# A change to a kernel

A Trainium2 kernel in raw Bass. Each change is traced through the code before it is run; then its result is given, and at the end why.

## The inputs

From the reference program:

~~~python
D_MODEL = 1024
BATCH = 1
SEQ = 1024
DEPTH = 2
GRID_W = 64
CTX_LEN = 256
HEAD_DIM = 64
GROUP_HEADS = 4
GROUP_WIDTH = GROUP_HEADS * HEAD_DIM
N_MIXERS = 4
MIX_WIDTH = N_MIXERS * GROUP_WIDTH
KV_HEADS = 2
KV_GROUPS = GROUP_HEADS // KV_HEADS
KV_WIDTH = KV_HEADS * HEAD_DIM
GDN_CONV = 3
GDN_CHUNK = 64
HGRN_CHUNK = 16
Q_BLOCK = 128
WINDOW = 128
ROPE_THETA = 10000.0
D_FF = 2816
FFN_CONV = 3
N_MOD = 6
EPS = 1e-6
NEG = -1e30
F32 = jnp.float32
IN_SIZES = (
    3 * GROUP_WIDTH,
    GROUP_WIDTH,
    2 * GROUP_HEADS,
    2 * GROUP_HEADS,
    GROUP_WIDTH,
    2 * KV_WIDTH,
    GROUP_WIDTH,
    2 * KV_WIDTH,
    GROUP_WIDTH,
    2 * GROUP_WIDTH,
    GROUP_WIDTH,
    GROUP_WIDTH,
)
IN_WIDTH = sum(IN_SIZES)
kernel_name = 'hybrid_parallel_heads_dit_block'
_drawn_inputs = setup_inputs
def setup_inputs(seed: int = 0) -> dict:
    key = jax.random.key(seed)
    ks = jax.random.split(key, 25)
    def normal(k, shape, scale):
        return jax.random.normal(k, shape, F32) * scale
    def gain(k, shape):
        return 1.0 + 0.05 * jax.random.normal(k, shape, F32)
    dt = jnp.exp(jax.random.uniform(ks[14], (DEPTH, 2, GROUP_HEADS), F32, math.log(1e-3), math.log(1e-1)))
    return {
        'x': normal(ks[0], (BATCH, SEQ, D_MODEL), 1.0),
        'c': normal(ks[1], (BATCH, D_MODEL), 1.0),
        'ctx': normal(ks[2], (BATCH, CTX_LEN, D_MODEL), 1.0),
        'c_ctx': normal(ks[3], (D_MODEL,), 1.0),
        'ada_w': normal(ks[4], (DEPTH, D_MODEL, N_MOD * D_MODEL), D_MODEL ** -0.5),
        'ada_b': normal(ks[5], (DEPTH, N_MOD * D_MODEL), 0.02),
        'norm_pre_mix': gain(ks[6], (DEPTH, D_MODEL)),
        'norm_post_mix': gain(ks[7], (DEPTH, D_MODEL)),
        'norm_pre_ffn': gain(ks[8], (DEPTH, D_MODEL)),
        'norm_post_ffn': gain(ks[9], (DEPTH, D_MODEL)),
        'w_in': normal(ks[10], (DEPTH, D_MODEL, IN_WIDTH), D_MODEL ** -0.5),
        'w_out': normal(ks[11], (DEPTH, MIX_WIDTH, D_MODEL), MIX_WIDTH ** -0.5),
        'gdn_conv_w': normal(ks[12], (DEPTH, GDN_CONV, 3 * GROUP_WIDTH), GDN_CONV ** -0.5),
        'gdn_a_log': jnp.log(jax.random.uniform(ks[13], (DEPTH, 2, GROUP_HEADS), F32, 1.0, 16.0)),
        'gdn_dt_bias': dt + jnp.log(-jnp.expm1(-dt)),
        'gdn_norm': gain(ks[15], (DEPTH, HEAD_DIM)),
        'attn_q_norm': gain(ks[16], (DEPTH, HEAD_DIM)),
        'attn_k_norm': gain(ks[17], (DEPTH, HEAD_DIM)),
        'swa_sink': normal(ks[18], (DEPTH, GROUP_HEADS), 0.5),
        'hgrn_lb_raw': normal(ks[19], (DEPTH, 2, GROUP_WIDTH), 0.5),
        'hgrn_norm': gain(ks[20], (DEPTH, HEAD_DIM)),
        'ffn_w_up': normal(ks[21], (DEPTH, D_MODEL, 2 * D_FF), D_MODEL ** -0.5),
        'ffn_conv_w': normal(ks[22], (DEPTH, FFN_CONV, 2 * D_FF), FFN_CONV ** -0.5),
        'ffn_conv_b': normal(ks[23], (DEPTH, 2 * D_FF), 0.02),
        'ffn_w_down': normal(ks[24], (DEPTH, D_FF, D_MODEL), D_FF ** -0.5),
    }
def setup_inputs(seed=0):
    import zlib
    import numpy as np
    out = dict(_drawn_inputs(seed))
    spreads = {}
    factors = {'gdn_norm': 2.953,
     'attn_q_norm': 8.0,
     'attn_k_norm': 8.0,
     'swa_sink': 59.076,
     'hgrn_lb_raw': 7.213,
     'hgrn_norm': 2.904,
     'ffn_conv_b': 4.096}
    for name, (base, spread) in spreads.items():
        noise = np.random.default_rng([zlib.crc32(name.encode()), seed]).standard_normal(out[name].shape)
        drawn = base * np.exp(spread * noise) if base else spread * noise
        out[name] = jnp.asarray(drawn.astype(out[name].dtype))
    for name, factor in factors.items():
        out[name] = (out[name] * factor).astype(out[name].dtype)
    return out
~~~

## The kernel

This version passes the check below. Parts that the changes do not touch are left out, as marked.

~~~python
from contextlib import ExitStack
import numpy as np
import concourse.bass as bass
from concourse import mybir
ALU = mybir.AluOpType
ACT = mybir.ActivationFunctionType
F32 = mybir.dt.float32
F32R = mybir.dt.float32r
U32 = mybir.dt.uint32
BF16 = mybir.dt.bfloat16
AX_X = mybir.AxisListType.X
P = 128
D_MODEL = 1024
SEQ = 1024
CTX = 256
T = SEQ + CTX
DEPTH = 2
HD = 64
H = 4
KD = D_MODEL // P
NT = T // P
# ... lines 22 to 29 left out
T_HF, T_HI, T_BK, T_BV, T_CK, T_CV, T_GK, T_GV, T_GQ, T_Z, T_BQ, T_CQ, T_HQ, T_HG, T_BETA = (
# ... lines 31 to 68 left out
C_SIN = C_COS + SEQ
NC = C_SIN + SEQ
N_BASE = C_EYE
N_MIX = C_BAND
SEGS = ((0, 512), (512, 512), (1024, 256))
def constants():
# ... lines 75 to 96 left out
    pos = np.arange(SEQ)
# ... lines 98 to 100 left out
    c[:, C_COS:C_COS + SEQ] = np.cos(ang.astype(np.float64))[:, pair].T
    c[:, C_SIN:C_SIN + SEQ] = np.sin(ang.astype(np.float64))[:, pair].T * np.where(i % 2, 1, -1)[:, None]
    return c
class Chip:
# ... lines 105 to 113 left out
    def sb(self, stack, name, shape, dt=F32, side=None):
        return stack.enter_context(self.nc.sbuf_tensor(f"{name}_{self.count}", shape, dt, side=side))
# ... lines 116 to 119 left out
    def banks(self, stack, name, n):
        return stack.enter_context(self.nc.psum_tensor(f"{name}_{self.count}", [P, n * 512], F32))
    def sem(self, stack, name):
        return stack.enter_context(self.nc.semaphore(f"{name}_{self.count}"))
    def sems(self, stack, name, n):
        return [self.sem(stack, f"{name}{i}") for i in range(n)]
    def mark(self, name):
        if name not in self.lent:
            if len(self.lent) == len(self.marks):
                self.marks.append(Mark(self.sem(self.whole, f"mark{len(self.marks)}")))
# ... lines 130 to 143 left out
        self.sem, self.base = sem, 0
    def at(self, n):
        return self.base + n
# ... lines 147 to 217 left out
def token_parts(n):
    return [(0, SEQ, 0)] + ([(SEQ, n, 1)] if n > SEQ else [])
# ... lines 220 to 226 left out
class Norm:
    def __init__(self, k, st, n, m_shift, m_scale, sq, acc, r, ps, spill=None, ada=None):
# ... lines 229 to 254 left out
    def scalar(self, act, between):
# ... lines 256 to 263 left out
        else:
# ... lines 265 to 277 left out
            for i, place in enumerate(self.ada_sums):
                ins = act.activation(self.ada_rows[:, i, :], place, ACT.Copy)
# ... lines 280 to 361 left out
        for lo, w in SEGS:
# ... lines 363 to 373 left out
    def ada_products(self, pe, first, last):
        if first == 0:
            pe.wait_ge(self.cond_done.sem, self.cond_done.at(1))
        for i in range(first, last):
            pe.wait_ge(self.ada_in[i].sem, self.ada_in[i].at(16))
            for c, place in enumerate(self.ada_sums):
                mm = pe.matmul(place, self.k.cond[:, i, :], self.ada_place(i)[:, c * 512:(c + 1) * 512],
# ... lines 381 to 394 left out
def input_projection_phase(k, a, layer):
    with k.phase() as st:
# ... lines 397 to 401 left out
        ps = [k.banks(st, f"ps{s}", 3) for s in range(2)]
# ... lines 403 to 408 left out
        n_own = SEQ if layer == DEPTH - 1 else T
# ... lines 410 to 417 left out
        if layer == 0:
            early = k.h[:, :, :].rearrange("p t n -> p (t n)").rearrange("p (i c) -> p i c", c=2 * D_MODEL)
            late = ada_w[:, :, :, :].rearrange("p s n c -> p s (n c)")
            extra = k.banks(st, "ada_sums", 2)
# ... lines 422 to 599 left out
def conv_parts(n):
    return [(0, SEQ)] + ([(SEQ, n)] if n > SEQ else [])
def gate_phase(k, o, oT_tile, z_tile, gain_col, n, ahead=None):
    with k.phase() as st:
# ... lines 604 to 607 left out
        ps = [k.banks(st, f"ps{s}", 3) for s in range(2)]
        z_in, sq_done, sum_done, ln_done, root_done, gain_done, gated_done, closed = (
            k.mark(m) for m in "z_in sq_done sum_done ln_done root_done gain_done gated_done closed".split())
        with k.nc.Block() as block:
# ... lines 612 to 629 left out
            def _(pe):
                for s in range(2):
                    pe.wait_ge(sq_done.sem, sq_done.at(s + 1))
                    for lo, w in SEGS[0:2 if n == SEQ else 3]:
# ... lines 634 to 651 left out
def chunk_of(d, i):
    return (i + NT - CTX // P) % NT if d == 0 else NT - 1 - i
def gdn_rows_phase(k, qkv, bg):
    with k.phase() as st:
        sq = k.sb(st, "sq", [P, 4, T])
        ps = [k.banks(st, f"ps{s}", 3) for s in range(2)]
# ... lines 658 to 746 left out
def gdn_mixer_phase(k, qkv, bg_rows, out, with_ctx):
    with k.phase() as st:
# ... lines 749 to 759 left out
        last = [bg_rows[:, 2 * P * d:2 * P * (d + 1)].rearrange("q (r a f) -> q r a f", r=2, a=2) for d in range(2)]
# ... lines 761 to 769 left out
        after = k.sb(st, "after", [P, 2, NT, H])
# ... lines 771 to 777 left out
        L = [k.banks(st, f"lv{d}", 2) for d in range(2)]
        KK = k.banks(st, "kk", 2)
        DT = k.banks(st, "dt", 1)
        O = k.banks(st, "o", 1)
        both = range(2)
# ... lines 783 to 820 left out
        def wants(c):
            return with_ctx or c < SEQ // P
# ... lines 823 to 846 left out
        with k.nc.Block() as block:
            @block.tensor
            def _(pe):
                def prologue():
# ... lines 851 to 854 left out
                    for n in range(batches):
                        place = ring[n % 5]
# ... lines 857 to 861 left out
                        if n < 5:
                            for e in range(4):
                                c, a = 2 * n + e // 2, e % 2
                                mm = pe.transpose(place[:, e * P:(e + 1) * P], qkv[:, 2 + a, c * P:(c + 1) * P],
                                                  k.const(C_IDENT))
                        else:
                            src = 4 if n < 10 else 2
                            for e in range(8):
                                c, r, a = 2 * (n % 5) + e // 4, e // 2 % 2, e % 2
                                for p in both:
                                    mm = pe.matmul(place[half[p], e * HD:(e + 1) * HD], qkv[half[p], src + a, toks(c, r)],
# ... lines 873 to 1051 left out
                def outputs_from_state(b, s):
# ... lines 1053 to 1057 left out
                    for d in both:
# ... lines 1059 to 1067 left out
                        for a in both:
                            for p in both:
                                at = 2 * P * d + P * a + HD * r
                                mm = pe.matmul(O[half[p], at:at + HD], state[half[p], d, a, :],
                                               qd[d][b % 2][half[p], a, HD * r:HD * (r + 1)],
                                               start=(fresh and a == 0), stop=False, skip_group_check=True)
                        mm.then_inc(o_begun[d].sem, 1)
                        fresh = False
                def outputs_from_chunk(b, s, d):
# ... lines 1077 to 1085 left out
                    for a in both:
                        for p in both:
                            at = 2 * P * d + P * a + HD * r
                            mm = pe.matmul(O[half[p], at:at + HD], vn[d][half[r], p, a, :],
                                           attn[d][b % 3][half[r], 2 * a + p, :], start=False, stop=True,
                                           skip_group_check=True)
# ... lines 1092 to 1152 left out
            def _(act):
                def prologue():
# ... lines 1155 to 1161 left out
                    for n in range(0, batches, 2):
                        act.wait_ge(turns_made.sem, turns_made.at(n + 1))
                        place = (ktok, vpar, kpar)[n // 5]
                        where = place[:, 2 * (n % 5):2 * (n % 5) + 2]
# ... lines 1166 to 1249 left out
            def _(dve):
                def prologue():
# ... lines 1252 to 1260 left out
                    for n in range(1, batches, 2):
                        dve.wait_ge(turns_made.sem, turns_made.at(n + 1))
                        place = (ktok, vpar, kpar)[n // 5]
                        where = place[:, 2 * (n % 5):2 * (n % 5) + 2]
# ... lines 1265 to 1277 left out
                def scores(f, d):
# ... lines 1279 to 1319 left out
                def new_state(b, s):
# ... lines 1321 to 1323 left out
                    for d in both:
                        r = order(d, s)
                        end = HD * r + (HD - 1 if d == 0 else 0)
                        dve.wait_ge(z_done[d].sem, z_done[d].at(2 * b + s + 1))
                        for a in both:
                            at = 512 * r + HD * a
                            ins = dve.scalar_tensor_tensor(state[:, d, a, :], state[:, d, a, :],
                                                           ecum[b % 2][:, d, a, end:end + 1], KK[:, at:at + HD],
                                                           ALU.mult, ALU.add)
                        ins.then_inc(state_done[d].sem, 1)
                def outputs(b):
# ... lines 1335 to 1339 left out
                    for d in both:
                        c = block_of(d, b)
                        place = out[:, :, c * P:(c + 1) * P]
                        dve.tensor_tensor(place, O[:, 2 * P * d:2 * P * (d + 1)].rearrange("q (a t) -> q a t", a=2), place,
                                          ALU.add).then_inc(o_added.sem, 1)
                prologue()
                for n in range(-1, steps + 3):
# ... lines 1347 to 1369 left out
                    scores(f, 0)
                    similarities(f, 1)
                    product_level(i, 4, 0)
                    scores(f, 1)
# ... lines 1374 to 1493 left out
def gdn_group(k, a, layer, with_ctx):
# ... lines 1495 to 1502 left out
    gate_phase(k, k.oT[:, 0:2, :], 0, T_Z, V_GNORM, T if with_ctx else SEQ, first_out_tile)
def hgrn_mixer_phase(k, o, with_ctx):
    with k.phase() as st:
# ... lines 1506 to 1519 left out
        pairs = [k.banks(st, f"pair{s}", 2) for s in range(3)]
        turned = [k.banks(st, f"turn{s}", 1) for s in range(2)]
        both = range(2)
        half = [slice(0, HD), slice(HD, P)]
        blocks = NT if with_ctx else SEQ // P
        n = blocks * P
        groups = [(0, 5), (5, blocks - 5)]
# ... lines 1527 to 1598 left out
        def widest_block(a, g, r, x):
# ... lines 1600 to 1602 left out
            keys = slice(HD * r + 32 * x, HD * r + 32 * x + 32)
            cols = slice(32 * (1 - x), 32 * (1 - x) + 32)
            return attn[keys, a, :, c0:c0 + w, cols], src[keys, :, :, cols]
        with k.nc.Block() as block:
# ... lines 1607 to 1618 left out
            def _(act):
# ... lines 1620 to 1624 left out
                def turns(first, place):
                    for g in range(3):
# ... lines 1627 to 1629 left out
                        act.activation(place[:, 4 * g:4 * g + w, :],
# ... lines 1631 to 1678 left out
            def _(dve):
# ... lines 1680 to 1704 left out
                def scale_queries(a, l, g):
                    first, last = 10 * g, min(10 * g + 10, 2 * blocks)
# ... lines 1707 to 1744 left out
                def output(a, g):
                    c0, w = groups[g]
                    dve.wait_ge(out_done.sem, out_done.at(2 * a + g + 1))
                    place = o[:, a, c0 * P:(c0 + w) * P].rearrange("q (c r m) -> q r c m", r=2, m=HD)
                    src = place_of("out", a, g)[:, :].rearrange("q (r y) -> q r y", r=2)[:, :, 0:w * HD]\
                        .rearrange("q r (c m) -> q r c m", m=HD)
                    dve.tensor_tensor(place, place, src, ALU.add).then_inc(out_added.sem, 1)
# ... lines 1752 to 1828 left out
            def _(pe):
# ... lines 1830 to 1834 left out
                def diagonal(a):
                    pe.wait_ge(diag_in.sem, diag_in.at(2 * a + 2))
                    for e, (lo, w) in enumerate(widths):
                        place = take_place("diag", a, e)
                        for at in range(0, w, 512):
                            m = min(512, w - at)
                            mm = pe.matmul(place[:, at:at + m], k.const(C_BLK), o[:, a, lo + at:lo + at + m],
                                           start=True, stop=True)
                        mm.then_inc(diag_done.sem, 1)
                def level(a, l):
                    for g, (c0, w) in enumerate(groups):
                        place = take_place("lv", a, l, g)
# ... lines 1847 to 1851 left out
                        for c in range(c0, c0 + w):
                            for r, p in ((0, 0), (1, 1), (1, 0), (0, 1)):
                                at = 512 * p + HD * (c - c0)
                                mm = pe.matmul(place[half[r], at:at + HD], faced_keys[half[p], c * P + HD * r:c * P + HD * (r + 1)],
# ... lines 1856 to 1868 left out
                def keys(a, d):
# ... lines 1870 to 1882 left out
                def within_chunks(a, g):
                    c0, w = groups[g]
                    place = take_place("out", a, g)
                    wait_read(pe, "lv", a, PAIRS - 2, 1)
                    wait_read(pe, "lv", a, PAIRS - 1, 1)
                    for c in range(c0, c0 + w):
                        for r in both:
                            for p in both:
                                at = 512 * r + HD * (c - c0)
                                mm = pe.matmul(place[half[p], at:at + HD], vt[half[r], a, c, half[p]],
                                               attn[half[r], a, p, c, :], start=(c == c0), stop=False,
                                               skip_group_check=True)
                    mm.then_inc(chunk_part.sem, 1)
                def from_states(a, g, d, last):
                    c0, w = groups[g]
                    place = place_of("out", a, g)
# ... lines 1899 to 1902 left out
                    for c in range(c0, c0 + w):
                        for r in both:
                            for p in both:
                                at = 512 * r + HD * (c - c0)
                                mm = pe.matmul(place[half[p], at:at + HD], states[a][half[p], d, when(d, c, r), :],
                                               queries_of(a, d)[half[p], 2 * c + r, :],
                                               start=False, stop=last, skip_group_check=True)
# ... lines 1910 to 1925 left out
                for d in both:
                    keys(0, d)
# ... lines 1928 to 1938 left out
                for d in both:
                    keys(1, d)
# ... lines 1941 to 1960 left out
def hgrn_group(k, with_ctx, ahead):
    with k.phase() as st:
        o = k.sb(st, "mixed_h", [P, 1, 2, T])
        hgrn_mixer_phase(k, o[:, 0], with_ctx)
        gate_phase(k, o[:, 0], 6, T_HG, V_HNORM, T if with_ctx else SEQ, ahead)
# ... lines 1966 to 1973 left out
class RowsAhead:
    def __init__(self, k, tiles, x, swapped, v):
        self.k, self.tiles, self.x, self.swapped, self.v = k, tiles, x, swapped, v
    def load(self, eng):
        k = self.k
        for j in range(3):
            rows = k.rows[self.tiles[j]]
            eng.dma_start(self.x[j], rows).then_inc(k.x_ahead[j].sem, 16)
            for e in range(2):
                eng.dma_start(self.swapped[j][e:P:2, 0:SEQ], rows[1 - e:P:2, 0:SEQ]).then_inc(k.swapped_ahead[j].sem, 16)
# ... lines 1984 to 1991 left out
def attention_rows_phase(k, rows, normed, extra, QA, QB, KA, KB, VO):
    with k.phase() as st:
        squares = k.sb(st, "squares", [P, 3, T]) if normed else None
        ps = [k.banks(st, f"ps{s}", 3) for s in range(2)]
# ... lines 1996 to 2002 left out
        cos, sin = k.table[:, 3 * P:3 * P + SEQ], k.table[:, 3 * P + SEQ:]
# ... lines 2004 to 2008 left out
        with k.nc.Block() as block:
            @block.sync
            def _(sp):
                if normed:
                    rows.load_values(sp)
                for g in range(2):
                    sp.wait_ge(hi_done.sem, hi_done.at(1 + g))
                    sp.dma_start(KB[own_rows[g], g, :].bitcast(F32), KA[own_rows[g], g, :].bitcast(F32)).then_inc(dup_in.sem, 16)
                for e in range(2):
                    for g in range(2):
                        sp.wait_ge(hi_done.sem, hi_done.at(3 + 2 * e + g))
                        sp.dma_start(QA[far_rows[g], 2 * g + e, :].bitcast(F32),
                                     QA[own_rows[g], 2 * g + e, :].bitcast(F32)).then_inc(dup_in.sem, 16)
                sp.wait_ge(dup_in.sem, dup_in.at(6 * 16))
            @block.scalar
            def _(act):
# ... lines 2025 to 2051 left out
                for g in range(2):
                    act.activation(KA[own_rows[g], g, :], x[0][own_rows[g], :], ACT.Copy).then_inc(hi_done.sem, 1)
                for e in range(2):
                    act.wait_ge(ready.sem, ready.at(2 + e))
                    for g in range(2):
                        act.activation(QA[own_rows[g], 2 * g + e, :], x[1 + e][own_rows[g], :], ACT.Copy)\
# ... lines 2058 to 2061 left out
            def _(dve):
                def partner(j):
                    dve.wait_ge(k.table_ahead.sem, k.table_ahead.at(16))
                    dve.wait_ge(k.swapped_ahead[j].sem, k.swapped_ahead[j].at(32))
                    if normed:
                        dve.scalar_tensor_tensor(swapped[j][:, 0:SEQ], swapped[j][:, 0:SEQ], k.vec(swapped_gains[j]), sin,
                                                 ALU.mult, ALU.mult).then_inc(sin_done.sem, 1)
                    else:
                        dve.tensor_tensor(swapped[j][:, 0:SEQ], swapped[j][:, 0:SEQ], sin, ALU.mult).then_inc(sin_done.sem, 1)
                def plain(j):
                    dve.wait_ge(k.x_ahead[j].sem, k.x_ahead[j].at(16))
                    dve.tensor_tensor(x[j][:, 0:SEQ], x[j][:, 0:SEQ], cos, ALU.mult).then_inc(cos_done.sem, 1)
                def itself(j):
                    dve.wait_ge(sq_done.sem, sq_done.at(j + 1))
                    dve.scalar_tensor_tensor(x[j][:, 0:SEQ], x[j][:, 0:SEQ], k.vec(gains[j]), cos, ALU.mult, ALU.mult)\
                        .then_inc(cos_done.sem, 1)
                    dve.tensor_scalar(x[j][:, SEQ:T], x[j][:, SEQ:T], k.vec(gains[j]), None, ALU.mult).then_inc(context_done.sem, 1)
                def together(j):
                    dve.wait_ge(sin_done.sem, sin_done.at(j + 1))
                    dve.wait_ge(cos_done.sem, cos_done.at(j + 1))
                    dve.tensor_tensor(x[j][:, 0:SEQ], x[j][:, 0:SEQ], swapped[j][:, 0:SEQ], ALU.add).then_inc(added.sem, 1)
# ... lines 2083 to 2087 left out
                def rest_of_keys():
                    for g in range(2):
                        dve.wait_ge(hi_done.sem, hi_done.at(g + 1))
                        dve.tensor_tensor(KA[far_rows[g], g, :], x[0][own_rows[g], :],
                                          KA[own_rows[g], g, :].bitcast(F32), ALU.subtract).then_inc(lo_dve.sem, 1)
                def rest_of_queries(e):
                    for g in range(2):
                        dve.wait_ge(hi_done.sem, hi_done.at(3 + 2 * e + g))
                        dve.tensor_tensor(QB[own_rows[g], 2 * g + e, :], x[1 + e][own_rows[g], :],
                                          QA[own_rows[g], 2 * g + e, :].bitcast(F32), ALU.subtract).then_inc(lo_dve.sem, 1)
# ... lines 2098 to 2122 left out
            def _(pool):
                def zero_queries(g):
                    return pool.memset(QB[far_rows[g], 2 * g:2 * g + 2, :].bitcast(F32), 0.0)
                if normed:
                    pool.memset(VO[:, :, :, HD:P], 1.0).then_inc(zero_done.sem, 1)
                    for g in range(2):
# ... lines 2129 to 2132 left out
                        pool.memset(KB[far_rows[g], g, :].bitcast(F32), 0.0).then_inc(zero_done.sem, 1)
                        pool.wait_ge(zero_done.sem, zero_done.at(4 * g + 3))
                        pool.memset(KB[one:one + 1, g, :].bitcast(F32), 1.0).then_inc(zero_done.sem, 1)
                        pool.wait_ge(zero_done.sem, zero_done.at(4 * g + 4))
                        pool.memset(KB[one + 32:one + 33, g, :].bitcast(F32), 1.0).then_inc(zero_done.sem, 1)
# ... lines 2138 to 2168 left out
class Queries:
    def __init__(self, g, heads, first, width, units, maxima):
        self.g, self.heads, self.first, self.width = g, heads, first, width
        self.units, self.maxima = units, maxima
def query_blocks(window, with_ctx):
    near_ctx = SEQ // P
    blocks = []
    for b in range(2):
        for h in range(H):
            q0 = 512 * b
            if not window:
                units = [[(j, h, q0, 512, 0, 0, ())] for j in (8, 9, 0, 1, 2, 3, 4, 5, 6, 7)]
                maxima = [(h, q0 + P * i, [(lo, n, lo) for lo, n in SEGS], (), 0, T) for i in range(4)]
            else:
                units = [[(near_ctx + j, h, q0, 512, 0, 0, ())] for j in range(2)]
                def piece(key, at):
                    lo, hi = max(key - 1, 4 * b), min(key + 1, 4 * b + 3)
                    bands = tuple((at + P * (c - lo), 2 if key < c else 1) for c in range(lo, hi + 1) if c != key)
                    return (key, h, P * lo, P * (hi + 1 - lo), at, P * (lo - 4 * b), bands)
                if b == 0:
                    units += [[piece(1, 0), piece(4, 384)], [piece(0, 0), piece(3, 256)], [piece(2, 0)]]
                else:
                    units += [[piece(6, 0), piece(3, 384)], [piece(7, 0), piece(4, 256)], [piece(5, 0)]]
# ... lines 2192 to 2205 stand in the diff
    with k.phase() as st:
        masks = k.sb(st, "masks", [P, 3, P], F32R)
        prob = k.sb(st, "prob", [P, 3, 512])
        negm = k.sb(st, "negm", [P, 3, 4])
        share = k.sb(st, "share", [HD, 2, 512])
# ... lines 2211 to 2218 stand in the diff
        masks_in, s1_done, max_done, neg_done, mrow_done, mhi_done, mlo_done, sink_done, s2_done, prob_done, \
            pv_done, den_done, share_done, out_done = (k.mark(n) for n in names)
        blocks = query_blocks(window, with_ctx)
        count = len(blocks)
# ... lines 2223 to 2234 stand in the diff
                here = []
            return here
        def rows_after(n, i):
            if n + 1 >= count:
                return False
            if window:
                return i == min(1, len(blocks[n].units) - 2)
            return i == (7 if n < 7 else 4 if n == 7 else 0)
        with k.nc.Block() as block:
            @block.sync
            def _(sp):
                if ahead is not None:
                    ahead.load(sp)
                    ahead.load_values(sp)
            @block.tensor
            def _(pe):
# ... lines 2251 to 2266 stand in the diff
                    pe.wait_ge(neg_done.sem, neg_done.at(n + 1))
                    if n:
                        pe.wait_ge(mlo_done.sem, mlo_done.at(n))
                    if n and window:
                        pe.wait_ge(sink_done.sem, sink_done.at(n))
                    for p in range(4):
                        mm = pe.matmul(mrow[far[g]:far[g] + HD, p * P:(p + 1) * P],
                                       negm[:, n % 3, p:p + 1].to_broadcast([P, HD]), k.const(C_IDENT),
                                       start=True, stop=True)
                    mm.then_inc(mrow_done.sem, 1)
                def products(n, i):
                    g, u = blocks[n].g, first_unit[n] + i
                    if i == 0:
                        pe.wait_ge(mlo_done.sem, mlo_done.at(n + 1))
                    if u >= 2:
                        pe.wait_ge(prob_done.sem, prob_done.at(u - 1))
                    for key, h, q, w, at, out, bands in blocks[n].units[i]:
                        cols = slice(key * P, (key + 1) * P)
                        pe.matmul(turned[u % 2][:, at:at + w], KA[:, g, cols], QA[:, h, q:q + w],
                                  start=True, stop=False)
                        mm = pe.matmul(turned[u % 2][:, at:at + w], KB[:, g, cols], QB[:, h, q:q + w],
                                       start=False, stop=True)
                        for b_at, which in bands:
                            mm = pe.matmul(turned[u % 2][:, b_at:b_at + P], masks[:, 0, :], masks[:, which, :],
                                           start=False, stop=True, skip_group_check=True)
                    mm.then_inc(s2_done.sem, 1)
                def values(n, i):
# ... lines 2294 to 2299 stand in the diff
                                       start=(i == 0 and e == 0), stop=(i == len(blocks[n].units) - 1),
                                       skip_group_check=True)
                    mm.then_inc(pv_done.sem, 1)
# ... lines 2303 to 2312 stand in the diff
                    for i in range(last + 1):
                        if i < last:
                            products(n, i + 1)
                        elif n + 1 < count:
                            products(n + 1, 0)
                        values(n, i)
                        for m, p in maxima_after(n, i):
                            maximum(m, p)
                        if rows_after(n, i):
                            max_rows(n + 1)
            @block.scalar
            def _(act):
                def exponential(n, i):
                    u = first_unit[n] + i
                    w = sum(piece[3] for piece in blocks[n].units[i])
# ... lines 2328 to 2332 left out
                def rows(n):
                    b = blocks[n]
                    o = far[b.g]
                    act.wait_ge(mrow_done.sem, mrow_done.at(n + 1))
                    place = QB[o:o + HD, b.heads[0]:b.heads[0] + len(b.heads), b.first:b.first + b.width]
                    act.activation(place, mrow[o:o + HD, 0:512].rearrange("p (a f) -> p a f", f=b.width), ACT.Copy)\
                        .then_inc(mhi_done.sem, 1)
                    if window:
                        if n >= 3:
                            act.wait_ge(den_done.sem, den_done.at(n - 2))
                        for e, h in enumerate(b.heads):
                            at = slice(e * b.width, (e + 1) * b.width)
                            ins = act.activation(sinks[HD:P, n % 3, at], mrow[o:o + HD, at], ACT.Exp,
                                                 scale=scale, bias=k.vecs[o:o + HD, V_SINK + h:V_SINK + h + 1])
                        ins.then_inc(sink_done.sem, 1)
                def inverse(n):
                    if window:
                        act.wait_ge(den_done.sem, den_done.at(n + 1))
                        sums = share[:, n % 2, :]
                    else:
# ... lines 2353 to 2355 left out
                        sums = outs[n % 2][HD:P, 0:512]
# ... lines 2357 to 2360 left out
                act.activation(masks[:, 0, :], k.const(C_IDENT), ACT.Copy)
                act.activation(masks[:, 1:3, :],
# ... lines 2363 to 2366 left out
                for n in range(count):
                    last = len(blocks[n].units) - 1
                    for i in range(last + 1):
                        if i < last:
                            exponential(n, i + 1)
                        elif n + 1 < count:
                            exponential(n + 1, 0)
                        if rows_after(n, i):
                            rows(n + 1)
                        if n and i == 0:
                            inverse(n - 1)
                inverse(count - 1)
            @block.vector
            def _(dve):
                def maximum(n, p):
                    lo, hi = blocks[n].maxima[p][4:6]
# ... lines 2383 to 2389 stand in the diff
                        heads = blocks[n].heads
                        if window:
                            for e, h in enumerate(heads):
                                part = negm[:, n % 3, 2 * e:2 * e + 4 // len(heads)]
                                last = dve.tensor_scalar(part, part, k.sink[:, h:h + 1], None, ALU.min)
                            last.then_inc(neg_done.sem, 1)
                        else:
                            dve.sem_inc(neg_done.sem, 1)
                def rows(n):
                    b = blocks[n]
                    o = far[b.g]
                    place = QB[o + 32:o + HD, b.heads[0]:b.heads[0] + len(b.heads), b.first:b.first + b.width]
                    dve.wait_ge(mhi_done.sem, mhi_done.at(n + 1))
                    if window:
                        dve.wait_ge(sink_done.sem, sink_done.at(n + 1))
                    dve.tensor_tensor(place, mrow[o + 32:o + HD, 0:512].rearrange("p (a f) -> p a f", f=b.width),
                                      place.bitcast(F32), ALU.subtract).then_inc(mlo_done.sem, 1)
                def denominator(n):
                    if window:
                        dve.wait_ge(pv_done.sem, pv_done.at(first_unit[n + 1]))
                        dve.wait_ge(sink_done.sem, sink_done.at(n + 1))
                        dve.tensor_tensor(share[:, n % 2, :], outs[n % 2][HD:P, 0:512], sinks[HD:P, n % 3, :],
                                          ALU.add).then_inc(den_done.sem, 1)
                def output(n):
                    b = blocks[n]
                    dve.wait_ge(share_done.sem, share_done.at(n + 1))
                    for e, h in enumerate(b.heads):
                        at = slice(e * b.width, (e + 1) * b.width)
                        ins = dve.tensor_tensor(
                            k.oT[HD * (h % 2):HD * (h % 2 + 1), oT_tile + b.g, b.first:b.first + b.width],
                            outs[n % 2][0:HD, at], share[:, n % 2, at], ALU.mult)
# ... lines 2421 to 2430 stand in the diff
                            maximum(m, p)
                        if rows_after(n, i):
                            rows(n + 1)
                        if n and i == 0:
                            denominator(n - 1)
                        if n and i == 1:
                            output(n - 1)
                denominator(count - 1)
                output(count - 1)
                dve.wait_ge(out_done.sem, out_done.at(count))
        for m in (mrow_done, mhi_done, mlo_done, neg_done, log_done, share_done, out_done):
            m.base += count
        for m in (s1_done, max_done):
# ... lines 2444 to 2446 left out
        if window:
# ... lines 2448 to 2455 left out
def attention_groups(k, a, with_ctx):
    with k.phase() as st:
        QA, QB = (k.sb(st, n, [P, H, T], F32R) for n in ("QA", "QB"))
        KA, KB = (k.sb(st, n, [P, 2, T], F32R) for n in ("KA", "KB"))
# ... lines 2460 to 2464 left out
        window = RowsAhead(k, (T_CK, T_CQ, T_CQ + 1, T_CV), [k.oT[:, t, :] for t in (0, 1, 4)],
                           [k.oT[:, 5, :], extra[:, 0, :], extra[:, 1, :]], extra[:, 2, :])
        attention_rows_phase(k, full, True, extra, QA, QB, KA, KB, VO)
        attention_phase(k, QA, QB, KA, KB, VO, 2, False, with_ctx, window)
        attention_rows_phase(k, window, False, extra, QA, QB, KA, KB, VO)
        attention_phase(k, QA, QB, KA, KB, VO, 4, True, with_ctx, DeltaQueriesAhead(k))
        k.table_ahead.base += 16
class Refresh:
    def __init__(self, k, segs, orders, m_gate, m_shift, m_scale, y, sq1, sq2, acc1, acc2, r1, r2, sums):
        self.k, self.segs, self.orders = k, segs, orders
# ... lines 2475 to 2483 left out
    def mod(self, m, s, t):
        c = 1 if self.segs[s][0] >= SEQ else 0
        return self.k.mods[:, m * KD + t, c:c + 1]
    def cols(self, s):
        lo, w = self.segs[s]
# ... lines 2489 to 2578 left out
        at = 256 * (s % 2)
# ... lines 2580 to 2627 left out
def segment_products(pe, place, w, rhs, cols, n_k, wait=None):
    for t in range(n_k):
        if wait is not None:
            wait(t)
        for i, (a, b) in enumerate(((0, 0), (1, 0), (0, 1))):
            mm = pe.matmul(place, w[a][:, t, :], rhs[b][:, t, cols],
                           start=(t == 0 and i == 0), stop=(t == n_k - 1 and i == 2))
    return mm
def mix_out_ffn_phase(k, a, layer, n):
    with k.phase() as st:
        hi_at = k.nc.sbuf_base - 4 * KD * T
        f = k.xT
        segs = [(0, 512), (512, 512), (1024, n - 1024)] if n > SEQ else [(0, 512)] + [(lo, 256) for lo in range(512, n, 256)]
        wide = segs[1][1] == 512
        last = len(segs) - 1
        tiles = range(KD)
        orders = [list(tiles) if s % 2 == 0 else list(reversed(tiles)) for s in range(last + 1)]
# ... lines 2645 to 2654 left out
        ps = [k.banks(st, f"ps{s}", 3) for s in range(2)]
        spare = k.banks(st, "spare", 2)
        sums = [spare[:, 0:512], spare[:, 512:1024]]
# ... lines 2658 to 2681 left out
        end = len(instances)
        loads, load_of, held, last_use = [], {}, {}, {}
        for i, (s, p, t) in enumerate(instances):
            if held.get(t % 4) != t:
                loads.append((t, last_use.get(t % 4)))
# ... lines 2687 to 2729 left out
        def close_layer(sp):
            for t in tiles:
                sp.dma_start(k.h[:, t, 0:n], k.x_dram[:, t, 0:n]).then_inc(x_back.sem, 16)
            if layer == DEPTH - 1:
                for t in tiles:
                    wait_closed(sp, t)
                    sp.dma_start(a["out"][:, t, :], k.xT[:, t, 0:SEQ]).then_inc(stored.sem, 16)
# ... lines 2737 to 2742 left out
        def sync_group(sp, j, first=False, last=False):
# ... lines 2744 to 2750 left out
        def tensor_first_up(pe):
            pe.wait_ge(evicted.sem, evicted.at(end))
# ... lines 2753 to 2777 left out
        def tensor_down(pe, parity, w=(wd_hi, wd_lo)):
# ... lines 2779 to 2783 left out
            for o in range(KD):
                s, cols = o % 2, slice(o * P, (o + 1) * P)
                weights, g = [x[:, :, cols] for x in w], (g_hi[:, parity], g_lo[:, parity])
                if o == 1:
                    pe.wait_ge(spare_free, 1)
                    pe.sem_inc(spare_free, -1)
                    for at in range(0, SEQ, 512):
                        mm = segment_products(pe, spare[:, at:at + 512], weights, g, slice(at, at + 512), FG)
                    if n > SEQ:
                        pe.wait_ge(ps_free[1], 1)
                        pe.sem_inc(ps_free[1], -1)
                        mm = segment_products(pe, ps[1][:, SEQ:n], weights, g, slice(SEQ, n), FG)
# ... lines 2796 to 2807 left out
        def round_down(act, hi=wd_hi, raw=wd_raw):
# ... lines 2809 to 2830 left out
        def scalar_group(act, j, parity, first=False, last=False):
# ... lines 2832 to 2871 left out
        def vector_down(dve, first=False, last_group=False):
# ... lines 2873 to 2882 left out
            for o in range(KD):
                s = o % 2
                if o == 1:
                    dve.wait_ge(spare_dve, 1)
                    dve.sem_inc(spare_dve, -1)
                    add(o, spare[:, :], 0, SEQ)
                    dve.sem_inc(spare_free, 1)
                    if n > SEQ:
                        add(o, ps[1][:, SEQ:n], SEQ, n)
# ... lines 2892 to 2947 left out
        def rest_down(pool, hi=wd_hi, raw=wd_raw, lo=wd_lo):
# ... lines 2949 to 2956 left out
        def pool_group(pool, parity, first=False, last=False):
# ... lines 2958 to 2981 left out
        with k.nc.Block() as block:
            @block.sync
            def _(sp):
# ... lines 2985 to 2996 left out
                sp.wait_ge(out_done.sem, out_done.at(end - 3))
# ... lines 2998 to 3000 left out
                sp.wait_ge(out_done.sem, out_done.at(end))
# ... lines 3002 to 3118 left out
            def _(dve):
# ... lines 3120 to 3162 left out
                dve.wait_ge(evicted.sem, evicted.at(end))
                dve.wait_ge(out_done.sem, out_done.at(end))
# ... lines 3165 to 3256 left out
        for m, count in ((w_hi_done, len(loads)), (w_lo_done, len(loads)), (o_hi_done, end), (o_lo_done, end),
                         (out_done, end), (evicted, end), (spilled, 16 * (last + 1))):
            m.base += count
def build(nc, a):
    k = Chip(nc)
    with ExitStack() as st:
# ... lines 3263 to 3283 left out
        for layer in range(DEPTH):
            with_ctx = layer < DEPTH - 1
            n = T if with_ctx else SEQ
# ... lines 3287 to 3306 left out
def layouts(x, c, ctx, c_ctx, ada_w, ada_b, norm_pre_mix, norm_post_mix, norm_pre_ffn, norm_post_ffn,
# ... lines 3308 to 3326 left out
    for l in range(DEPTH):
        w = w_in[l]
        qkv_z, beta, a, rest = w[:, :1024], w[:, 1024:1032], w[:, 1032:1040], w[:, 1040:].copy()
        for at in (0, 512):
            q = rest[:, at:at + 256].reshape(-1, H, HD)[:, heads]
            rest[:, at:at + 256] = q.reshape(-1, 256)
        last = np.zeros((D_MODEL, P), w.dtype)
        last[:, BETA_ROW:BETA_ROW + 8] = beta
        last[:, G_ROW:G_ROW + 8] = a
        ins.append(tiles(np.concatenate([qkv_z, rest, last], 1), KD)[list(TILE_ORDER)])
# ... lines 3337 to 3352 left out
        vecs.append(v)
# ... lines 3354 to 3359 left out
def kernel(**inputs):
# ... lines 3361 to 3366 left out
    aps["out"] = nc.dram_tensor("out_0_dram", (P, KD, SEQ), F32, kind="ExternalOutput").ap()
# ... lines 3368 to 3370 left out
    return got.transpose(1, 0, 2).reshape(D_MODEL, SEQ).T.reshape(1, SEQ, D_MODEL)
~~~

## The check

Each version is built for the chip and then run in the instruction-level simulator with its race detector on. The run must end, and the outputs must be finite and agree with the reference within bounds. A version can fail by a data race, a semaphore race, a deadlock, NaN or inf, wrong values, a read of memory that it has not written, or a refusal by the build. The simulator fills memory that was never written with NaN and refuses most reads of bytes that still belong to an earlier tile.

## Change 1, to the kernel above

~~~diff
--- before.py
+++ after.py
@@ -2192,14 +2192,16 @@
                 maxima = []
                 for c in range(4 * b, 4 * b + 4):
                     lo, hi = max(c - 1, 0), min(c + 1, 7)
-                    bands = (((512, 1),) if c > 0 else ()) + (((512 + P * (c + 1 - lo), 2),) if c < 7 else ())
-                    maxima.append((h, P * c, [(SEQ, CTX, 256), (P * lo, P * (hi + 1 - lo), 512)], bands,
-                                   256, 512 + P * (hi + 1 - lo)))
+                    w = P * (hi + 1 - lo)
+                    near, at_ctx, first, end = (1024, 768, 768, 1024 + w) if c % 2 and len(blocks) > 1 else (512 - w, 512, 512 - w, 768)
+                    bands = (((near, 1),) if c > 0 else ()) + (((near + P * (c + 1 - lo), 2),) if c < 7 else ())
+                    maxima.append((h, P * c, [(P * lo, w, near), (SEQ, CTX, at_ctx)], bands, first, end))
             blocks.append(Queries(h // 2, [h], q0, 512, units, maxima))
     if with_ctx:
         for g in range(2):
             units = [[(near_ctx + j, 2 * g + x, SEQ, CTX, CTX * x, CTX * x, ()) for x in range(2)] for j in range(2)]
-            maxima = [(2 * g + x, SEQ + P * i, [(SEQ, CTX, 256)], (), 256, 512) for x in range(2) for i in range(2)]
+            maxima = [(2 * g + x, SEQ + P * i, [(SEQ, CTX, 512 + 512 * i)], (), 512 + 512 * i, 768 + 512 * i)
+                      for x in range(2) for i in range(2)]
             blocks.append(Queries(g, [2 * g, 2 * g + 1], SEQ, CTX, units, maxima))
     return blocks
 def attention_phase(k, QA, QB, KA, KB, VO, oT_tile, window, with_ctx, ahead=None):
@@ -2211,8 +2213,9 @@
         sinks = k.sb(st, "sinks", [P, 3, 512])
         scores = k.banks(st, "scores", 3)
         turned = [k.banks(st, f"turned{s}", 1) for s in range(2)]
-        outs = [k.banks(st, f"outs{s}", 1) for s in range(2)]
-        mrow = k.banks(st, "mrow", 1)
+        spare = k.banks(st, "outs", 3)
+        outs = [spare[:, 512 * s:512 * s + 512] for s in range(2)]
+        mrow = spare[:, 1024:1536]
         names = ("masks_in s1_done max_done neg_done mrow_done mhi_done mlo_done sink_done s2_done prob_done "
                  "pv_done den_done share_done out_done").split()
         log_done = k.mark("log_done")
@@ -2223,12 +2226,14 @@
         first_unit = [sum(len(b.units) for b in blocks[:n]) for n in range(count + 1)]
         scale = HD ** -0.5
         far = [HD * (1 - g) for g in range(2)]
+        def scores_of(n, p):
+            return spare if p % 2 and n < (2 if window else 1) else scores
         def maxima_after(n, i):
             last = len(blocks[n].units) - 1
             if window:
                 here = [(n + 2, p) for p in range(4) if min(p, last) == i] if n + 2 < count else []
             elif n + 1 < 8:
-                here = [(n + 1, i // 2)] if i % 2 == 0 and i < 8 else []
+                here = [(n + 1, i // 2)] if i % 2 == 0 and (2 if n == 0 else 0) <= i < 8 else []
             elif n == 7 and with_ctx:
                 here = [(8, i)] if i < 4 else [(9, i - 5)] if 5 <= i < 9 else []
             else:
@@ -2251,16 +2256,22 @@
                 def maximum(n, p):
                     h, q, keys, bands, lo, hi = blocks[n].maxima[p]
                     g = blocks[n].g
-                    if 4 * n + p:
-                        pe.wait_ge(max_done.sem, max_done.at(4 * n + p))
+                    place = scores_of(n, p)
+                    taken, shared = 4 * n + p, window and n > 1
+                    if shared or n < (2 if window else 1):
+                        taken -= 1
+                    if taken > 0:
+                        pe.wait_ge(max_done.sem, max_done.at(taken))
                     for first, w, at in keys:
-                        pe.matmul(scores[:, at:at + w], QA[:, h, q:q + P], KA[:, g, first:first + w],
+                        if shared and at // 512 == 1:
+                            pe.wait_ge(max_done.sem, max_done.at(4 * n + p))
+                        pe.matmul(place[:, at:at + w], QA[:, h, q:q + P], KA[:, g, first:first + w],
                                   start=True, stop=False)
-                        mm = pe.matmul(scores[:, at:at + w], QB[:, h, q:q + P], KB[:, g, first:first + w],
+                        mm = pe.matmul(place[:, at:at + w], QB[:, h, q:q + P], KB[:, g, first:first + w],
                                        start=False, stop=True)
-                    for at, which in bands:
-                        mm = pe.matmul(scores[:, at:at + P], masks[:, 0, :], masks[:, which, :],
-                                       start=False, stop=True, skip_group_check=True)
+                        for b_at, which in bands if (first, w, at) == keys[0] else ():
+                            pe.matmul(place[:, b_at:b_at + P], masks[:, 0, :], masks[:, which, :],
+                                      start=False, stop=True, skip_group_check=True)
                     mm.then_inc(s1_done.sem, 1)
                 def max_rows(n):
                     g = blocks[n].g
@@ -2294,6 +2305,8 @@
                     g, u = blocks[n].g, first_unit[n] + i
                     if i == 0 and n >= 2:
                         pe.wait_ge(out_done.sem, out_done.at(n - 1))
+                    if window and u == 0:
+                        pe.wait_ge(max_done.sem, max_done.at(8))
                     pe.wait_ge(prob_done.sem, prob_done.at(u + 1))
                     for e, (key, h, q, w, at, out, bands) in enumerate(blocks[n].units[i]):
                         mm = pe.matmul(outs[n % 2][:, out:out + w], VO[:, g, key, :], prob[:, u % 3, at:at + w],
@@ -2303,10 +2316,12 @@
                 pe.wait_ge(masks_in.sem, masks_in.at(1))
                 for p in range(4):
                     maximum(0, p)
+                if window:
+                    for p in range(2):
+                        maximum(1, p)
                 max_rows(0)
-                if window:
-                    for p in range(4):
-                        maximum(1, p)
+                for p in range(2, 4) if window else range(1):
+                    maximum(1, p)
                 products(0, 0)
                 for n in range(count):
                     last = len(blocks[n].units) - 1
@@ -2383,7 +2398,7 @@
                     dve.wait_ge(s1_done.sem, s1_done.at(4 * n + p + 1))
                     if p == 0 and n >= 3:
                         dve.wait_ge(mrow_done.sem, mrow_done.at(n - 2))
-                    last = dve.tensor_reduce(negm[:, n % 3, p:p + 1], scores[:, lo:hi], AX_X, ALU.max, negate=True)
+                    last = dve.tensor_reduce(negm[:, n % 3, p:p + 1], scores_of(n, p)[:, lo:hi], AX_X, ALU.max, negate=True)
                     last.then_inc(max_done.sem, 1)
                     if p == 3:
                         dve.wait_ge(max_done.sem, max_done.at(4 * n + 4))
@@ -2421,10 +2436,12 @@
                     ins.then_inc(out_done.sem, 1)
                 for p in range(4):
                     maximum(0, p)
+                if window:
+                    for p in range(2):
+                        maximum(1, p)
                 rows(0)
-                if window:
-                    for p in range(4):
-                        maximum(1, p)
+                for p in range(2, 4) if window else range(1):
+                    maximum(1, p)
                 for n in range(count):
                     for i in range(len(blocks[n].units)):
                         for m, p in maxima_after(n, i):
~~~

### Trace

1. The hunks, in order.
- `query_blocks`, window: near keys and context keys get new columns. The layout depends on `c % 2 and len(blocks) > 1`; band columns and the reduce range follow it.
- `query_blocks`, context blocks: columns `512 + 512 * i`.
- PSUM: `outs` (two tensors of 1 bank) and `mrow` (1 bank) become views of `spare`, 3 banks.
- `scores_of` sends odd `p` of the first blocks to `spare`; `maxima_after` skips i = 0 for n = 0 without window.
- PE `maximum`: weaker first wait on `max_done`, a second wait for bank 1, and bands moved behind the first key.
- `values`: a wait for `max_done` 8 if `window and u == 0`.
- PE and DVE preludes: part of block 1 goes before `max_rows(0)` / `rows(0)`. The DVE reduce reads `scores_of(n, p)`.

2. Space and operand form. Before: 3 + 2 + 2 + 1 = 8 banks; after: 3 + 2 + 3 = 8. `outs[0]` is `spare` bank 0, `outs[1]` bank 1, `mrow` bank 2. Slicing an already sliced view, partitions included, also happens to `x[0][own_rows[g], :]`, where `x` holds `k.oT[:, t, :]`. `for b_at, which in bands if ... else ():` is legal Python. Nothing to refuse here.

3. Window columns. For c = 0, w = 256, near = 256, context at 512, range 256 to 768. For c = 1 in blocks 0 and 1, w = 384, near = 128, range 128 to 768. For c = 1 in block 2 on (`len(blocks)` is 2 or more there), near = 1024, context at 768, range 768 to 1408. For c = 7 with b = 1, w = 256, range 768 to 1280. Each range is exactly the union of the two matmul regions, so no unwritten column is reduced. Near pieces lie within bank 0 (128 to 512) or bank 2 (1024 to 1408), context within bank 1. Bands: key c - 1 is first at `near`, key c + 1 at `near + P * (c + 1 - lo)`; for c = 1 that is 128 + 256 = 384, the third piece. Correct.

4. Accumulation flags. Can the context's `start=True` wipe the near bits before the bands add? The Trainium skill's PSUM page says that `first_mm` clears the whole 2 KiB bank on the written quadrants. Near and context always lie in different banks, and the bands follow the near key's two matmuls inside its own loop trip. `mm` for `s1_done` is the last context matmul; the skill's TensorE page says that MATMULs complete in program order, so the earlier bands are done too. For non-window keys `bands` is empty.

5. First blocks, window, PE waits. With n < 2, `taken = 4n + p - 1`.
- (0,0) and (0,1): -1 and 0, no wait; `scores` and `spare` are both fresh.
- (0,2): 1, so (0,0) has been reduced from `scores`. (0,3): 2, so (0,1) has been reduced from `spare`.
- (1,0): 3, covering (0,2). (1,1): 4, covering (0,3). (1,2): 5; (1,3): 6.
Each wait covers the previous user of the same tensor. `max_done` rises only from DVE reduces, in queue order, so a count of k means the first k are finished.

6. Does `max_rows(0)`, now after (1,1), collide with a DVE read of `spare`? It writes `spare` columns 1024 to 1535, bank 2. Window maxima in `spare` end at column 768, in banks 0 and 1. ACT's `rows(0)` and DVE's `rows(0)` read bank 2 only, while PE writes (1,3) to banks 0 and 1. Disjoint banks, so no collision.

7. `outs` against the early maxima, window. `values(0, 0)` writes bank 0 of `spare`, which (1,3) may still hold. `if window and u == 0: pe.wait_ge(max_done.sem, max_done.at(8))` waits until all eight reduces of blocks 0 and 1 are done. `values(1, ...)` on `outs[1]` comes later on PE. Closed.

8. Non-window block 0. Odd `p` writes `spare` 0 to 1279, the `mrow` bank included. (0,2) waits 1 and (0,3) waits 2, as in step 5. `max_rows(0)` waits `neg_done.at(1)`, raised by DVE only after `wait_ge(max_done.sem, max_done.at(4 * n + 4))`. All reduces of block 0 are therefore over before PE writes `mrow`, and `values(0, 0)` is behind that wait on PE. For n = 1 on, `taken` stays `4n + p`, the full wait. (1,0) is issued in the prelude; `maxima_after(0, i)` gives (1,1), (1,2), (1,3) at i = 2, 4, 6. No maximum is lost or repeated.

9. Shared banks, window, n >= 2. Take (2,0): `taken = 7`, so (1,2), the last in `scores`, is done. Near goes to bank 0; the context at 512 gives 512 // 512 = 1, so PE waits for 8. Then (2,1): `taken = 8`; near goes to bank 2, while DVE may read (2,0) in banks 0 and 1. Its context at 768 is in bank 1 as well, and 768 // 512 = 1 waits for 9, so (2,0) is over. (2,2): `taken = 9`, so (2,0) is over in bank 0, while DVE may read (2,1) in banks 1 and 2; the context waits for 10. Middle trip (5,0): 19 covers index 18 = (4,2), the last in bank 0, and DVE's (4,3) is in banks 1 and 2. No shared bank is written early.

10. Context blocks, window: (8,0) at 512 waits 31, then 32 for bank 1. (8,1) at 1024 is bank 2; `taken = 32`, so (7,3), its last user, is done, and DVE can be reading only (8,0) in bank 1. (8,2) at bank 1 waits 34. (9,3) at bank 2 waits 38, index 37 = (9,1), the last in bank 2. Ranges 512 to 768 and 1024 to 1280 match the single key. In the non-window call the same columns get full waits.

11. Queue orders. PE, window: (0,0) to (0,3), (1,0), (1,1), `max_rows(0)`, (1,2), (1,3), `products(0, 0)`. DVE: the same maxima with `rows(0)` at the same place. `max_rows(0)` needs `neg_done` 1, raised on DVE after (0,3), before (1,0). DVE's `rows(0)` needs ACT's `mhi_done`, which needs `mrow_done`, which PE gives before (1,2). ACT's prelude is partly left out (2363 to 2366); it is untouched by the diff. In the steady loop, each second wait asks for the reduce just before in DVE's order, which the old code asked for at the top of `maximum`. No cycle appears. `values(0, 0)` waits for 8 after PE has issued all eight. The `negm` slots 0 and 1 are fresh for blocks 0 and 1, and for n >= 3 the `mrow_done` wait remains.

12. Base counts: the diff adds no increment to any mark; `s1_done` and `max_done` still rise by 4 per block, so the unchanged base updates fit both calls.

13. The weighing: no fault was found. The riskiest access is the odd near write into bank 2 while DVE still reduces banks 0 and 1; it is closed by `taken -= 1`, which still covers the bank's last user, and by the second wait at `at // 512 == 1` for the context bank. The borrowed `outs` bank is closed by `max_done.at(8)`. The forecast is a pass, with the small remaining doubt in the lines left out.

Verdict before the run: it passes the check (chance of passing: 92 in 100).

### Result

The version passed the check.

## Why change 1 passed

A near version failed with a data race:

~~~text
PsumBankConflict: PSUM bank conflict (core 0): DVE READ(scores_11) and the earlier PE WRITE(scores_11) both use PSUM bank 1, partitions 0-31, and nothing orders them: the earlier instruction is PE instruction #3487 and engine DVE is only synchronized with PE instructions through #3485.
Prior Instruction I-5172 :  PE Matmult out=[dt.float32@scores_11_set+768:[[1536, 128], [1, 256]]] in=[dt.float32r@KB_7_set+1024:[[2560, 128], [1, 256]], dt.float32r@QB_7_set+128:[[5120, 128], [1, 128]]] start_tensor_calc=False stop_tensor_calc=True tile_size=(128, 128) tile_position=(0, 0) 
[cut]
~~~

From that version to this one (the hunks that bear on the fault; one other is left out):

~~~diff
--- before.py
+++ after.py
@@ -2194,12 +2194,12 @@
                     lo, hi = max(c - 1, 0), min(c + 1, 7)
                     w = P * (hi + 1 - lo)
-                    near, at_ctx, first, end = (1024, 768, 768, 1024 + w) if c % 2 else (512 - w, 512, 512 - w, 768)
+                    near, at_ctx, first, end = (1024, 768, 768, 1024 + w) if c % 2 and len(blocks) > 1 else (512 - w, 512, 512 - w, 768)
                     bands = (((near, 1),) if c > 0 else ()) + (((near + P * (c + 1 - lo), 2),) if c < 7 else ())
-                    maxima.append((h, P * c, [(SEQ, CTX, at_ctx), (P * lo, w, near)], bands, first, end))
+                    maxima.append((h, P * c, [(P * lo, w, near), (SEQ, CTX, at_ctx)], bands, first, end))
             blocks.append(Queries(h // 2, [h], q0, 512, units, maxima))
     if with_ctx:
         for g in range(2):
             units = [[(near_ctx + j, 2 * g + x, SEQ, CTX, CTX * x, CTX * x, ()) for x in range(2)] for j in range(2)]
-            maxima = [(2 * g + x, SEQ + P * i, [(SEQ, CTX, 512 + 256 * i)], (), 512 + 256 * i, 768 + 256 * i)
+            maxima = [(2 * g + x, SEQ + P * i, [(SEQ, CTX, 512 + 512 * i)], (), 512 + 512 * i, 768 + 512 * i)
                       for x in range(2) for i in range(2)]
             blocks.append(Queries(g, [2 * g, 2 * g + 1], SEQ, CTX, units, maxima))
@@ -2228,5 +2228,5 @@
         far = [HD * (1 - g) for g in range(2)]
         def scores_of(n, p):
-            return spare if not window and n == 0 and p % 2 else scores
+            return spare if p % 2 and n < (2 if window else 1) else scores
         def maxima_after(n, i):
             last = len(blocks[n].units) - 1
@@ -2258,17 +2258,19 @@
                     g = blocks[n].g
                     place = scores_of(n, p)
-                    if window or n == 0:
-                        if 4 * n + p >= 2:
-                            pe.wait_ge(max_done.sem, max_done.at(4 * n + p - 1))
-                    else:
-                        pe.wait_ge(max_done.sem, max_done.at(4 * n + p))
+                    taken, shared = 4 * n + p, window and n > 1
+                    if shared or n < (2 if window else 1):
+                        taken -= 1
+                    if taken > 0:
+                        pe.wait_ge(max_done.sem, max_done.at(taken))
                     for first, w, at in keys:
+                        if shared and at // 512 == 1:
+                            pe.wait_ge(max_done.sem, max_done.at(4 * n + p))
                         pe.matmul(place[:, at:at + w], QA[:, h, q:q + P], KA[:, g, first:first + w],
                                   start=True, stop=False)
                         mm = pe.matmul(place[:, at:at + w], QB[:, h, q:q + P], KB[:, g, first:first + w],
                                        start=False, stop=True)
-                    for at, which in bands:
-                        mm = pe.matmul(place[:, at:at + P], masks[:, 0, :], masks[:, which, :],
-                                       start=False, stop=True, skip_group_check=True)
+                        for b_at, which in bands if (first, w, at) == keys[0] else ():
+                            pe.matmul(place[:, b_at:b_at + P], masks[:, 0, :], masks[:, which, :],
+                                      start=False, stop=True, skip_group_check=True)
                     mm.then_inc(s1_done.sem, 1)
                 def max_rows(n):
~~~

The tightest place is PSUM bank 1 of `scores`: in the window call's head blocks from n = 2 on, every maximum puts its 256 context columns there, even ones at 512, odd ones at 768. The odd maxima of blocks 0 and 1 use bank 1 of `spare` instead. While DVE reduces one maximum, PE already starts the next.

In the near version's window call PE waited only for `4 * n + p - 1`, which for (0,1) is no wait at all, and odd and even maxima of block 0 shared `scores`. Its message shows the second context matmul of (0,1): `scores_11_set+768`, `KB_7_set+1024`, `QB_7_set+128`. That is #3487, the second matmul PE issues for (0,1), so #3485, up to which DVE is synchronized, is the last of (0,0). The DVE read is therefore the reduce of (0,0), columns 256 to 768, in banks 0 and 1. The columns are disjoint but the bank is shared. The message and the Trainium skill's PSUM page agree on the rule: a PE write and a DVE read of one bank and quadrant must be ordered.

Two lines protect the passing version. For n < 2, `scores_of` sends odd `p` to `spare`. From n = 2, `if shared and at // 512 == 1:` waits for `4 * n + p`, so the preceding reduce has finished before bank 1 is written. The near keys come first in `keys`, in bank 0 or 2, which the preceding reduce does not touch; their earlier start stays legal.

On a chip. No chip run of this version is shown, and a pass in the simulator leaves that open.

The trace in hindsight. Steps 5 and 3 decided the place that the near version's message names: (0,1) needs no wait because it goes to `spare`. Step 9 covered the blocks from n = 2: for (2,1), `taken` is 8 while (2,0) may still be read in banks 0 and 1, and the context write at 768 waits for 9. The result settles the doubt about the left-out ACT prelude in step 11 as far as the simulator's run goes. Step 12 rested on left-out base updates, and step 2 on `x` being the `k.oT` views, whose binding in `attention_rows_phase` is left out.

To carry over. When a wait on a reused PSUM tensor is loosened by one, list the banks each piece of the next write and of the pending read touches; disjoint columns in one bank and quadrant still need the full wait.
